# A change to a kernel

A Trainium2 kernel in raw Bass. Each change is traced through the code before it is run; then its result is given, and at the end why.

## The inputs

From the reference program:

~~~python
D_MODEL = 1024
BATCH = 1
SEQ = 1024
DEPTH = 2
GRID_W = 64
CTX_LEN = 256
N_EVEN = (DEPTH + 1) // 2
N_ODD = DEPTH // 2
N_MOD = 6
EPS = 1e-6
POOL_WINDOWS = (2, 4, 8, 16)
N_POOL = 4
POOL_GROUP = 3 * D_MODEL // 16
POOL_WIDTH = N_POOL * POOL_GROUP
FOURIER_WIDTH = D_MODEL // 4
AB_WIDTH = POOL_WIDTH + FOURIER_WIDTH
HEAD_DIM = 64
N_Q_HEADS = D_MODEL // 128
N_KV_HEADS = N_Q_HEADS // 4
GQA_GROUP = N_Q_HEADS // N_KV_HEADS
WINDOW = 128
BLOCK = 128
ROPE_THETA = 10000.0
RWKV_HEADS = D_MODEL // 128
RWKV_WIDTH = RWKV_HEADS * HEAD_DIM
DECAY_LORA = 64
AAA_LORA = 64
GATE_LORA = 128
GN_EPS = 64e-5
ATT_WIDTH = N_Q_HEADS * HEAD_DIM
KV_WIDTH = N_KV_HEADS * HEAD_DIM
CD_SIZES = (ATT_WIDTH, KV_WIDTH, KV_WIDTH, 3 * RWKV_WIDTH, DECAY_LORA, AAA_LORA, GATE_LORA)
CD_WIDTH = 2560
CD_OUT = ATT_WIDTH + RWKV_WIDTH
D_FF = 2816
kernel_name = 'hybrid_pool_fourier_swa_rwkv7_dit'
~~~

The reference program's inputs, by name, type and shape:

~~~text
x: float32 [1, 1024, 1024]
c: float32 [1, 1024]
ctx: float32 [1, 256, 1024]
c_ctx: float32 [1024]
ada_w: float32 [2, 1024, 6144]
ada_b: float32 [2, 6144]
norm1: float32 [2, 1024]
norm2: float32 [2, 1024]
ffn_up: float32 [2, 1024, 5632]
ffn_conv: float32 [2, 3, 5632]
ffn_down: float32 [2, 2816, 1024]
ab_w_in: float32 [1, 1024, 1024]
pool_w: float32 [1, 4, 192, 192]
pool_scale: float32 [1, 768]
fourier_w: float32 [1, 256, 256]
ab_w_out: float32 [1, 1024, 1024]
cd_w_in: float32 [1, 1024, 2560]
q_norm: float32 [1, 64]
k_norm: float32 [1, 64]
attn_sink: float32 [1, 8]
rwkv_conv: float32 [1, 3, 1536]
rwkv_w0: float32 [1, 2, 512]
rwkv_w2: float32 [1, 2, 64, 512]
rwkv_a0: float32 [1, 2, 512]
rwkv_a2: float32 [1, 2, 64, 512]
rwkv_k_k: float32 [1, 512]
rwkv_k_a: float32 [1, 512]
rwkv_r_k: float32 [1, 8, 64]
rwkv_lnx_w: float32 [1, 512]
rwkv_lnx_b: float32 [1, 512]
rwkv_g_up: float32 [1, 128, 512]
cd_w_out: float32 [1, 1024, 1024]
~~~

## The kernel

This version passes the check below. Parts that the changes do not touch are left out, as marked.

~~~python
import numpy as np
import concourse.bass as bass
from concourse import mybir
ALU = mybir.AluOpType
ACT = mybir.ActivationFunctionType
AX = mybir.AxisListType
F32 = mybir.dt.float32
F32R = mybir.dt.float32r
P = 128
D = 1024
KT = D // P
SEQ = 1024
# ... lines 13 to 33 left out
class Kernel:
    def __init__(self, nc, a, out):
# ... lines 36 to 38 left out
        self.sems = []
# ... lines 40 to 58 left out
        self.eye = place("eye", [P, P], F32)
        self.eye2 = place("eye2", [P, P // 2], F32)
# ... lines 61 to 65 left out
        self.ps = nc.psum_tensor("ps", [P, 2, 4, 512], F32).__enter__()
# ... lines 67 to 72 left out
    def sem(self, name):
        sem = self.nc.alloc_semaphore(name)
        self.sems.append(sem)
        return sem
    def phase_over(self):
        self.nc.clear_and_free_semaphores(self.sems)
        self.nc.all_engine_barrier(sem_only=True)
        self.sems = []
# ... lines 81 to 92 left out
class Weights:
    def __init__(self, K, name, dram, nblk):
        self.K, self.dram, self.nblk = K, dram, nblk
# ... lines 96 to 107 left out
    def divide_one(self, pool, raw, slot, nth, turn, to=None):
        K = self.K
        hi, lo = to or (K.whi[:, slot, :], K.wlo[:, slot, :])
        pool.wait_ge(self.loaded[raw], 16 * (turn + 1))
# ... lines 112 to 116 left out
    mm = None
# ... lines 118 to 123 left out
def bank_cols(K, slot, cols=COLS):
# ... lines 125 to 132 left out
        mm = pe.matmul(bank[32 * j:32 * j + 32, :], K.cond[:, k, :], piece[:, i * 512:(i + 1) * 512],
                       start=k == 0, stop=k == KT - 1)
# ... lines 135 to 137 left out
        mm = pe.transpose(bank[:, b * P:(b + 1) * P], row[:, b * P:(b + 1) * P], K.eye[:, :])
# ... lines 139 to 146 left out
def gains_of(dve, K, n, conds=(0, 1)):
# ... lines 148 to 158 left out
        self.K, self.n = K, n
# ... lines 160 to 168 left out
    def bank(self, c):
        return self.K.ps[:, c % 2, 3, :]
# ... lines 171 to 176 left out
        return sum(1 for i in range(8 * c + k) if i % 8 in self.POOL_KS)
# ... lines 178 to 180 left out
        K = self.K
# ... lines 182 to 263 left out
        mm = pe.matmul(K.ps[:, slot, c, 0:width], wt[:, s, w], x[:, k, at:at + width],
                       start=start and n == 0, stop=stop and n == 2)
    return mm
class TokenNorm(NormStream):
    def __init__(self, K, n, n_chunks, added, t_at=None):
        self.K, self.n, self.added = K, n, added
# ... lines 270 to 319 left out
def start_phase(K):
    nc, a = K.nc, K.a
    K.za = K.place("za", [P, 6, PW], F32, at=K.s_at)
    K.zb = K.place("zb", [P, 2, NT], F32, at=K.s_at + 4 * 6 * PW)
# ... lines 324 to 328 left out
    K.dft_g = K.place("dft_g", [P, 2, 512], F32, at=K.ring_at + 8320)
# ... lines 330 to 341 left out
    rows_done, row_out, turned, mod_done, gains = [K.sem(f"ada_{x}") for x in (
# ... lines 343 to 351 left out
    with nc.Block() as block:
# ... lines 353 to 380 left out
        def _(pool):
# ... lines 382 to 385 left out
            pool.memset(K.eye[:, :], 0.0).then_inc(eye0, 1)
# ... lines 387 to 402 left out
        def _(act):
# ... lines 404 to 414 left out
            act.copy(row[:, :], K.ps[:, 0, 0, :]).then_inc(row_out, 1)
# ... lines 416 to 421 left out
            def evict(m):
                act.wait_ge(done, m + 1)
                z = bank_cols(K, m % 2)
                if m < 6:
                    act.copy(K.za[:, m, ZA_AT[0]:ZA_AT[0] + SEQ], z[:, 0:SEQ])
                    act.copy(K.za[:, m, ZA_AT[1]:ZA_AT[1] + CTX], z[:, SEQ:NT]).then_inc(stored, 1)
                else:
                    act.copy(K.zb[:, m - 6, :], z).then_inc(stored, 1)
            act.wait_ge(zeroed, 3)
            for m in range(KT):
                if m == 2:
                    for half in range(2):
                        act.wait_ge(g_done, half + 1)
                        act.copy(K.dft_g[:, half, :], K.ps[:, 1, 3, :]).then_inc(g_out, 1)
                evict(m)
                if m == 3:
                    act.wait_ge(piece_used, 16)
                    act.copy(row2[:, :], K.ps[:, 0, 3, :]).then_inc(row_out, 1)
                if m == 6:
                    act.wait_ge(piece_used, 32)
                    act.copy(row2[:, :], K.ps[:, 0, 3, :]).then_inc(row_out, 1)
        @block.tensor
        def _(pe):
# ... lines 445 to 455 left out
            ada_turn(pe, K, K.ps[:, 0, 1, :], row).then_inc(turned, 1)
# ... lines 457 to 483 left out
            for m in range(2, KT):
                pe.wait_ge(W.split, m + 1)
                pe.wait_ge(stored, m - 1)
                for k in range(KT):
# ... lines 488 to 495 left out
                    if m in (4, 7) and k == 5:
# ... lines 497 to 501 left out
                        ada_turn(pe, K, K.ps[:, 1, 3, :], row2).then_inc(turned, 1)
# ... lines 503 to 506 left out
        def _(dve):
# ... lines 508 to 511 left out
            dve.wait_ge(turned, 1)
# ... lines 513 to 531 left out
            dve.tensor_tensor(K.eye2[:, :], K.eye[:, 0:64], K.eye[:, 64:128], ALU.add).then_inc(gains, 1)
# ... lines 533 to 549 left out
            def quad_mods(quad):
                dve.wait_ge(turned, quad + 1)
# ... lines 552 to 566 left out
class OutProduct:
    def __init__(self, K, tag, dram, layer, n_chunks, y_dram):
        self.K, self.dram, self.layer, self.y_dram = K, dram, layer, y_dram
# ... lines 570 to 583 left out
        K = self.K
# ... lines 585 to 591 left out
        K = self.K
# ... lines 593 to 608 left out
        K = self.K
# ... lines 610 to 617 left out
    def round_y(self, act, c, k):
# ... lines 619 to 622 left out
        act.copy(self.K.uhi[:, k, x], self.y[k][:, x]).then_inc(self.y_hi, 1)
    def split_y(self, dve, c, k):
        K = self.K
# ... lines 626 to 630 left out
        K = self.K
# ... lines 632 to 652 left out
        K, norm = self.K, self.norm
# ... lines 654 to 702 left out
class InProduct:
    STEPS = {(1, 5): [0], (1, 6): [1], (1, 7): [2], (2, 0): [3], (2, 2): [4], (2, 4): [5], (2, 6): [6], (2, 7): [7]}
    def __init__(self, K, end_added):
        self.K = K
# ... lines 707 to 740 left out
        K, W, norm = self.K, self.W, self.norm
# ... lines 742 to 764 left out
    def act(self, act):
        K, norm, st, rc = self.K, self.norm, self.st, self.K.S("rconv")
# ... lines 767 to 778 left out
        for m in range(ZT + 1):
# ... lines 780 to 792 left out
            elif m == 18:
                act.activation(st[0:64, m % 3, :], z[0:64, :], ACT.Tanh)
                act.copy(st[64:128, m % 3, :], z[64:128, :]).then_inc(self.ready, 1)
            elif m == 19:
                act.activation(o, z, ACT.Sigmoid).then_inc(self.ready, 1)
            else:
                act.copy(o, z).then_inc(self.ready, 1)
# ... lines 800 to 812 left out
        K, norm, st, rc = self.K, self.norm, self.st, self.K.S("rconv")
# ... lines 814 to 827 left out
        self.K = K
# ... lines 829 to 852 left out
        K = self.K
# ... lines 854 to 861 left out
def ffn_phase(K, tag, dram, layer, cols, segs, y_dram=None, out=None):
# ... lines 863 to 905 left out
    with nc.Block() as block:
# ... lines 907 to 920 left out
        def _(pool):
            all_ks = [(c, k) for c in range(len(cols)) for k in norm.POOL_KS]
            def up(g, par):
# ... lines 924 to 929 left out
                for q in range(4):
# ... lines 931 to 938 left out
                    turn = (2 * g if is_early(g) else 3 * g - 1) + q // 2
# ... lines 940 to 1124 left out
def pool_fourier_phase(K):
    nc, a = K.nc, K.a
    za, zb = K.za, K.zb
    HALF = SEQ // 2
# ... lines 1129 to 1149 left out
    with nc.Block() as block:
# ... lines 1151 to 1228 left out
        def _(act):
            for t in range(NPQ):
                act.wait_ge(pq_done, t + 1)
                n = 256 if t == FT4 else 512
                act.copy(PQ[:, t, 0:n], K.ps[:, 1, t % 3, 0:n]).then_inc(pq_out, 1)
            for n, m in enumerate(order):
# ... lines 1235 to 1240 left out
                if m >= 6:
                    act.copy(even[:, m - 6, :], K.ps[:, 0, 2 * (m - 6), :])
                    act.copy(yt[:, HALF:HALF + 1], K.ps[:, 1, m - 6, CTX:CTX + 1])
                    act.copy(yt[:, SEQ:NT], K.ps[:, 1, m - 6, 0:CTX]).then_inc(y_out, 1)
# ... lines 1245 to 1264 left out
def attention_phase(K):
# ... lines 1266 to 1306 left out
    eye = K.place("att_eye", [P, P], F32R, at=K.ring_at + 13824)
# ... lines 1308 to 1311 left out
    S = lambda n: K.sem("att_" + n)
# ... lines 1313 to 1316 left out
    fac_done, normed, turned, cos_done, sin_done, roped = [
        S(x) for x in ("factor", "normed", "turned", "cos", "sin", "roped")]
# ... lines 1319 to 1321 left out
        S(x) for x in ("scored", "maxed", "topped", "exp", "ds", "es", "den", "rden")]
    p_turned, p_act, p_dve, pv_done, rs_done, y_done = [
        S(x) for x in ("p_turned", "p_act", "p_dve", "pv", "rs", "y")]
# ... lines 1325 to 1330 left out
    bank = lambda n: K.ps[:, n // 4, n % 4, :]
# ... lines 1332 to 1376 left out
    with nc.Block() as block:
# ... lines 1378 to 1406 left out
        def _(pool):
# ... lines 1408 to 1419 left out
            def low_of(c, blocks):
# ... lines 1421 to 1425 left out
                for hh in range(1 if c in (3, Q10B) else 2):
                    pool.wait_ge(q_hi, 2 * q_seq(c) + hh + 1)
                    src, dst = slice(64 * hh, 64 * hh + 64), slice(64 - 64 * hh, 128 - 64 * hh)
# ... lines 1429 to 1461 left out
        def _(pe):
# ... lines 1463 to 1477 left out
            def turn(c):
                g, x, col, w = chunk(c)
                if x == 2:
                    pe.wait_ge(normed, k_seq(c) + 1)
                else:
                    pe.wait_ge(q_in[x], 16 * (g + 1))
                pe.matmul(turn_ps(c), rot if x == 2 else rotq[:, :], X[:, x_at(x, col):x_at(x, col) + w],
                          start=True, stop=True).then_inc(turned, 1)
# ... lines 1486 to 1628 left out
        def _(act):
# ... lines 1630 to 1643 left out
            def high(c):
# ... lines 1645 to 1650 left out
                if x == 2:
                    act.copy(khi[:, g, col:col + w], X[:, r]).then_inc(k_hi, 1)
# ... lines 1653 to 1655 left out
                for hh in range(2):
                    q = slice(64 * hh, 64 * hh + 64)
                    act.copy(qs[q, 2 * x + hh, col:col + w], X[q, r]).then_inc(q_hi, 1)
# ... lines 1659 to 1675 left out
            def p_copy(b, j):
# ... lines 1677 to 1682 left out
                act.copy(pT[:, t % RING, :, :].rearrange("p h c -> p (h c)"), pt_ps(t)).then_inc(p_act, 1)
            def spread_out(b):
# ... lines 1685 to 1687 left out
                act.copy(rs[:, :], rs_ps).then_inc(rs_done, 1)
# ... lines 1689 to 1734 left out
        def _(dve):
# ... lines 1736 to 1740 left out
            def rope(c):
# ... lines 1742 to 1744 left out
                dve.wait_ge(turned, n + 1)
# ... lines 1746 to 1752 left out
            def low_of(c):
# ... lines 1754 to 1760 left out
                for hh in ((1,) if c in (3, Q10B) else (0, 1)):
                    dve.wait_ge(q_hi, 2 * q_seq(c) + hh + 1)
                    src, dst = slice(64 * hh, 64 * hh + 64), slice(64 - 64 * hh, 128 - 64 * hh)
                    dve.tensor_tensor(qs[dst, 2 * x + hh, col:col + w], X[src, r], qs[src, 2 * x + hh, col:col + w],
# ... lines 1765 to 1810 left out
            dve.tensor_copy(eye[:, :], K.eye[:, :]).then_inc(consts, 1)
# ... lines 1812 to 1849 left out
CL = 64
NC = NT // CL
NL = SEQ // CL
# ... lines 1853 to 1855 left out
TILES = PAIRS * TOK
RGROUPS = TILES // 2
LV = 5
NS = 3
GAP = 5
STAGES = 5 + 2 * LV
GN_EPS = 64e-5
class Rwkv:
    def __init__(self, K):
        self.K = K
        self.at, self.low = K.u_at, K.w_at
        keep, low = self.keep, self.low_keep
        self.AZ = K.place("rw_az", [P, NS, 4, P], F32, at=K.ring_at)
        self.PX = K.place("rw_px", [P, NS, 4, CL], F32, at=K.ring_at + 6144)
        self.M = K.place("rw_m", [P, NS, 4, CL], F32, at=K.ring_at + 12288)
        self.TS = low("ts", [P, NS, 22, CL])
        self.XX = low("x", [P, NS, 2, 4, CL])
        self.TW = low("tw", [P, NS, 4, P])
        self.XT0 = keep("xt0", [P, NS, 4, CL])
        self.ar = keep("ar", [P, 3, 2, 2, 2, P])
        self.beta = keep("beta", [P, 3, 2, 256])
        self.kappa = keep("kappa", [P, 3, 2, 256])
        self.v = keep("v", [P, 3, 256])
        self.G = keep("G", [P, 2, NC, CL])
        self.HP = keep("HP", [P, 2, NC, CL])
# ... lines 1881 to 1885 left out
        self.S = keep("S", [P, 2, 2, CL])
# ... lines 1887 to 1903 left out
        self.mask = keep("mask", [P, 3, 2, CL])
        self.level = keep("level", [P, 2 + 2 * LV, CL])
# ... lines 1906 to 1919 left out
        return t
    def low_keep(self, name, shape):
        t = self.K.place("rw_" + name, shape, F32, at=self.low)
        self.low += -(-4 * int(np.prod(shape[1:])) // 32) * 32
        assert self.low <= self.K.u_at, name
        return t
def rwkv_phase(K):
    nc, a = K.nc, K.a
    R = Rwkv(K)
# ... lines 1929 to 1936 stand in the diff
    v_in = sems("v_in", 3)
    stored = sems("stored", 2)
    (const_in, tail_in, eyes, one_set, halves, b1_ready, b1_read, b2_ready, b2_read, s_init, sg_done, kk2_done,
     c_done, cx_done, e_done, pend_done, x_done, km_done, inv_done, akk_done, scaled, sum_done, bp_done,
     be_done, squared, inv_v_done, shifted, moved, move_out, read, read_out, fin, y_early_in) = [K.sem("rw_" + n) for n in (
         "const_in", "tail_in", "eyes", "one_set", "halves", "b1_ready", "b1_read", "b2_ready", "b2_read",
         "s_init", "sg_done", "kk2_done", "c_done", "cx_done", "e_done", "pend_done", "x_done", "km_done",
         "inv_done", "akk_done", "scaled", "sum_done", "bp_done", "be_done", "squared", "inv_v_done", "shifted",
         "moved", "move_out", "read", "read_out", "fin", "y_early_in")]
    both = [(c, hp) for hp in range(2) for c in range(2)]
    HALF = [slice(0, 64), slice(64, 128)]
# ... lines 1948 to 1957 left out
    def latents_upto(g):
        return sum(latent_group(x) for x in range(g + 1))
# ... lines 1960 to 1962 left out
    FIRST, DRAIN, LAST = -2 * GAP, 5 * TILES + 10, 5 * TILES + 33
    def tile_at(k, age):
        i = k // GAP - age
        return (i, k % GAP + GAP * age) if 0 <= i < TILES else None
    def follow(k):
        i, e = (k - 16) // GAP, (k - 16) % GAP
        return (i // TOK, 2 * (i % TOK) + e // 2) if k >= 16 and i < TILES and e in (0, 2) else None
    def trail(k):
# ... lines 1971 to 1973 left out
        i, e = (k - 1) // GAP - TOK, (k - 1) % GAP
# ... lines 1975 to 1997 left out
        return tail_at(k, 0) is not None or tail_at(k, 2) is not None
    def scans(k):
        return [] if k >= DRAIN else [(which, p, n) for which, x in ((0, follow(k)), (1, trail(k))) if x is not None
                for p, n in [x] if n >= 1]
    def last_steps(k):
        n = k - DRAIN
        return ([(0, NC - 2 + n)] if n < 2 else []) + ([(1, 4 + n)] if 4 + n < NC else [])
    LAST_STEPS = [x for k in range(DRAIN, LAST) for x in last_steps(k)]
# ... lines 2006 to 2017 stand in the diff
    def uses_b2(k):
        g, r = prep(k)
        return g is not None and (r in LORA or r == SUMS or r == GATE and latent_group(g)) or tail_at(k, 1) is not None
    def direction(which, p):
        return p % 2 if which == 0 else 1 - p % 2
# ... lines 2023 to 2039 stand in the diff
    def spread_read(g):
        return b1_after(slot_of(g, SPREAD))
    def sums_read(g):
        return b2_after(slot_of(g, SUMS))
    def bonus_read(g):
        return b1_after(slot_of(g, BONUS))
    def gate_read(g):
        while not latent_group(g):
# ... lines 2048 to 2060 left out
    def at(kind, h, d):
        return kind + 2 * d + h
# ... lines 2063 to 2068 left out
    STARTS = {x: n + 1 for n, x in enumerate(sorted([(w, p) for w in range(2) for p in range(PAIRS)],
                                                    key=lambda x: start_slot(*x)))}
    def bank(s, b):
        return K.ps[:, s // 2, 2 * (s % 2) + b, :]
    def banks(s):
        return K.ps[:, s // 2, 2 * (s % 2):2 * (s % 2) + 2, :]
    B1, B2 = K.ps[:, 1, 2, :], K.ps[:, 1, 3, :]
    def units(ap):
        return ap.rearrange("p (h d) c -> p h d c", h=2)
    def over_heads(m):
        return m.rearrange("p (o d) c -> p o d c", o=1).to_broadcast([P, 2, 2, CL])
    def both_ways(x):
        return x.rearrange("p (o c) -> p o c", o=1).to_broadcast([P, 2, 256])
    def y_turns(s, turn):
        return sum(latent(token_tile(i)) for i in range(s, s + NS * turn, NS))
    SIDE = [slice(0, 64), slice(64, 128)]
    with nc.Block() as engines:
        @engines.sync
        def _(sp):
# ... lines 2088 to 2108 left out
            for g in range(RGROUPS):
                if g + 2 < RGROUPS:
                    sp.wait_ge(be_done, g + 1)
                    sp.wait_ge(bp_done, latents_upto(g))
                    if g:
                        sp.wait_ge(b2_read, gate_read(g))
                    load(g + 2)
                if g + 3 < RGROUPS:
                    i = 2 * g + 1
                    sp.wait_ge(turned[i % NS], i // NS + 1)
# ... lines 2119 to 2129 left out
            while done < 4 * PAIRS:
                p, j = done // 4, done % 4 + 1
                if done == 4 * PAIRS - 4:
                    i = TILES - 1
                    sp.wait_ge(o_out[i % NS], i // NS + 1)
                    sp.wait_ge(o_done[(i - 1) % NS], (i - 1) // NS + 1)
# ... lines 2136 to 2145 left out
        def _(pool):
# ... lines 2147 to 2154 left out
            pool.memset(R.one[:, 0, 0::CL], 0.0).then_inc(one_set, 1)
            pool.memset(R.one[:, 1, CL - 1::CL], 0.0).then_inc(one_set, 1)
# ... lines 2157 to 2160 left out
            for k in range(FIRST, LAST):
                g, r = prep(k)
                if g is not None and r == SUMS:
                    pool.wait_ge(b2_read, sums_read(g))
                    pool.tensor_tensor(R.inv[:, :], R.ss[:, :], R.expo[:, :], ALU.pow).then_inc(inv_done, 1)
                t = tail_at(k, 1)
                if t is not None:
                    n = tails_before(*t)
                    pool.wait_ge(b2_read, var_read(n))
                    pool.tensor_tensor(R.inv_v[:, :], R.sv[:, :], R.expo[:, :], ALU.pow).then_inc(inv_v_done, 1)
        @engines.tensor
        def _(pe):
            def spread(inv):
                for tl in range(2):
                    for h in range(2):
                        mm = pe.matmul(B1[HALF[h], 256 + tl * P:256 + (tl + 1) * P],
                                       inv[:, 2 * tl + h:2 * tl + h + 1].to_broadcast([P, 64]), K.eye[:, :],
# ... lines 2178 to 2183 left out
            def background(k):
                g, r = prep(k)
                if uses_b1(k):
                    pe.wait_ge(b1_read, B1_USED[k])
                    if lora_before(k) is not None:
                        pe.wait_ge(b2_read, b2_after(lora_before(k)))
                    for which, p, n in scans(k):
# ... lines 2191 to 2195 left out
                        pe.wait_ge(o_out[i % NS], i // NS + 1)
# ... lines 2197 to 2200 left out
                        if latent(t):
                            for q in SIDE:
                                mm = pe.matmul(B1[q, 128 + which * 64:192 + which * 64], R.S[q, which, n % 2, :],
                                               R.Q[q, d, c * CL:(c + 1) * CL], start=True, stop=True)
# ... lines 2205 to 2221 left out
            def last_scans(k):
                if k == DRAIN:
                    pe.wait_ge(b1_read, B1_USED[DRAIN])
                    for i in range(TILES - NS, TILES):
                        pe.wait_ge(o_out[i % NS], i // NS + 1)
                        pe.wait_ge(y_out[i % NS], y_turns(i % NS, i // NS + 1))
                for which, n in last_steps(k):
# ... lines 2229 to 2235 left out
                            mm = pe.matmul(bank(2 - 2 * which, n % 2)[q, 0:64], R.G[q, d, c, :], R.S[q, which, n % 2, :],
                                           start=True, stop=True)
                        mm.then_inc(moved, 1)
                    if (which, n - 1 - which) in LAST_STEPS:
                        pe.wait_ge(read_out, LAST_STEPS.index((which, n - 1 - which)) + 1)
                    for q in SIDE:
                        mm = pe.matmul(bank(1, n % 2)[q, 0:64] if which else bank(2, 1)[q, 0:64], R.S[q, which, n % 2, :],
                                       R.Q[q, d, c * CL:(c + 1) * CL], start=True, stop=True)
                    mm.then_inc(read, 1)
# ... lines 2245 to 2251 stand in the diff
                        pe.wait_ge(const_in, 32)
                        pe.wait_ge(b1_read, B1_USED[k])
                        for part, side in ((0, 0), (1, 1), (0, 1), (1, 0)):
                            to = (B2[:, 0:256], B1[:, 256:512])[part]
                            mm = pe.matmul(to[SIDE[side], :], R.mats[SIDE[part], g // 5, way, 64 * side:64 * side + 64],
                                           R.wal[SIDE[part], g % 2, :], start=True, stop=True)
                    if g is not None and r == SUMS:
                        pe.wait_ge(kk2_done, g + 1)
                        pe.wait_ge(one_set, 8)
                        for tl in range(2):
                            mm = pe.matmul(B2[:, 2 * tl:2 * tl + 2], R.kk2[:, tl * P:(tl + 1) * P], R.heads[:, :],
                                           start=True, stop=True)
                    t = tail_at(k, 1)
                    if t is not None:
                        pe.wait_ge(squared, tails_before(*t) + 1)
                        for tl in range(2):
                            mm = pe.matmul(B2[:, 8 + 2 * tl:10 + 2 * tl], R.sq[:, tl * P:(tl + 1) * P], R.heads[:, :],
                                           start=True, stop=True)
                    if g is not None and r == GATE and latent_group(g):
                        n = sum(1 for x in range(g % 2, g + 1, 2) if latent_group(x))
                        pe.wait_ge(gl_in[g % 2], 16 * n)
                        mm = pe.matmul(B2[:, 0:256], R.mats[:, g // 5, 2, :], R.gl[:, g % 2, :], start=True, stop=True)
                    mm.then_inc(b2_ready, 1)
            def tile_step(k, age):
                i, n = tile_at(k, age)
                s, turn, t = i % NS, i // NS, token_tile(i)
                g, tl = i // 2, t % 2
                b0, b1 = bank(s, 0), bank(s, 1)
                ar = R.ar[:, g % 3, tl]
                def toks(c):
                    return slice(tl * P + 64 * c, tl * P + 64 * c + 64)
                if n == 0:
                    if turn:
                        pe.wait_ge(o_out[s], turn)
                        pe.wait_ge(y_out[s], y_turns(s, turn))
# ... lines 2287 to 2300 stand in the diff
                        for d in range(2):
                            halves_of = ar[:, d, :, :].rearrange("p m (c x) -> p (m c) x", c=2)
                            for c, hp in both:
                                to = bank(s, hp)[HALF[c], kind * 256:(kind + 1) * 256].rearrange("p (m d x) -> p d m x", m=2, d=2)
                                mm = pe.matmul(to[:, d], src[HALF[hp], g % 3, d, toks(c)],
                                               halves_of[HALF[hp], c ^ d:3 + c:2 + c - (c ^ d), :], start=True, stop=True)
                    mm.then_inc(pairs[s], 1)
                elif n == 2:
                    pe.wait_ge(masked[s], turn + 1)
                    pe.wait_ge(xt0_out[s], turn + 1)
                    for d in range(2):
# ... lines 2312 to 2322 stand in the diff
                        pe.wait_ge(z_out[s], turn + 1)
                    for h in range(2):
                        for c in range(2):
                            for d in range(2):
                                xt = XX[HALF[c], s, side(j - 1, h, d), h, :] if j else XT0[HALF[c], s, 2 * h + d, :]
# ... lines 2328 to 2343 stand in the diff
                        return q, XX[HALF[q], s, side(j - 1, h, d) if j else h, 2 + c, :], PX[HALF[q], s, 2 * c + h, :]
                    for h, d in HD:
                        for c in range(2):
                            q, x, px = operands(h, d, c)
                            to = c ^ d if j == LV - 1 else c
                            mm = pe.matmul(bank(s, q)[HALF[to], P + h * CL:P + (h + 1) * CL], x, px,
                                           start=True, stop=True)
                    if j < LV - 1:
                        for c in range(2):
                            for h, d in HD:
                                q, x, px = operands(h, d, c)
                                to = side(j + 1, h, d)
                                mm = pe.matmul(bank(s, q)[HALF[to], 256 + c * CL:256 + (c + 1) * CL], px, x,
                                               start=True, stop=True)
                    mm.then_inc(sq_done[s], 1)
                    if n == ZSTEP:
                        for h, d in HD:
                            for c in range(2):
                                mm = pe.matmul(bank(s, c)[HALF[c ^ d], 384 + h * CL:384 + (h + 1) * CL],
                                               TS[HALF[c], s, at(KA, h, d), :], TS[HALF[c], s, VALUE + h, :],
                                               start=True, stop=True)
                        mm.then_inc(z_done[s], 1)
                elif n == 3 + 2 * LV:
                    pe.wait_ge(xt_out[s], LV * (turn + 1))
                    for h, d in HD:
                        for c in range(2):
                            mm = pe.matmul(bank(s, d)[HALF[c], h * P:(h + 1) * P], XX[HALF[c ^ d], s, d, h, :],
                                           AZ[HALF[c ^ d], s, 2 * h + d, :], start=True, stop=True)
                    mm.then_inc(w_done[s], 1)
                else:
                    pe.wait_ge(w_out[s], turn + 1)
                    for d in range(2):
                        for c, hp in both:
                            gq = bank(s, c)[HALF[hp], d * P:(d + 1) * P]
                            to, x = (gq, BR + 1) if latent(t) else (gq[:, 0:CL], 1)
                            to = to.rearrange("p (k c) -> p k c", c=CL)
                            mm = pe.matmul(to, TW[HALF[c], s, 2 * d + hp, 0:64],
                                           TS[HALF[c], s, at(BETA, hp, d):at(BETA, hp, d) + x:BR, :], start=True, stop=True)
                        for c, hp in both:
                            pe.matmul(bank(s, c)[HALF[hp], 256 + d * CL:256 + (d + 1) * CL], TS[HALF[c], s, at(KAPPA, hp, d), :],
                                      TS[HALF[c], s, VALUE + hp, :], start=True, stop=False)
                        for c, hp in both:
                            mm = pe.matmul(bank(s, c)[HALF[hp], 256 + d * CL:256 + (d + 1) * CL],
                                           TS[HALF[c], s, at(BETA, hp, d), :], TW[HALF[c], s, 2 * d + hp, 64:128],
                                           start=False, stop=True)
                    if latent(t):
                        for d in range(2):
                            for c, hp in both:
                                pe.matmul(bank(s, c)[HALF[hp], 384:448], TS[HALF[c], s, VALUE + hp, :],
                                          TS[HALF[c], s, at(KR, hp, d), :], start=d == 0, stop=False)
                            for c, hp in both:
                                mm = pe.matmul(bank(s, c)[HALF[hp], 384:448], TW[HALF[c], s, 2 * d + hp, 64:128],
                                               TS[HALF[c], s, at(BR, hp, d), :], start=False, stop=d == 1)
                    mm.then_inc(o_done[s], 1)
            for k in range(FIRST, DRAIN):
                for what in PE_ORDER[k % 10]:
                    if what in AGES:
                        if tile_at(k, AGES.index(what)) is not None:
                            tile_step(k, AGES.index(what))
                    elif what == "b":
# ... lines 2404 to 2411 left out
        def _(act):
# ... lines 2413 to 2424 left out
            def lora(k):
                g, r = prep(k)
                if g is not None and r in LORA:
# ... lines 2428 to 2433 left out
                    act.wait_ge(b2_ready, b2_after(k))
                    act.activation(R.sg[:, way, :], B2[:, 0:256], ACT.Tanh, bias=R.der[:, p, way:way + 1], scale=0.5)
                    act.activation(R.ta[:, way, :], B1[:, 256:512], ACT.Tanh, bias=R.der[:, p, 2 + way:3 + way],
                                   scale=0.5).then_inc(b2_read, 1)
                    act.wait_ge(b2_read, b2_after(k))
                    act.activation(R.sg[:, way, :], R.sg[:, way, :], ACT.Copy, bias=0.5, scale=0.5).then_inc(sg_done, 1)
            def sums(k):
                g, r = prep(k)
                t = tail_at(k, 1)
                if g is not None and r == SUMS or t is not None:
                    act.wait_ge(b2_ready, b2_after(k))
                    if t is not None:
# ... lines 2446 to 2449 left out
                        ins = act.activation(R.sv[:, :], B2[:, 8:12], ACT.Identity, bias=R.geps[:, 0:1], scale=1.0 / 64)
                    if g is not None and r == SUMS:
                        ins = act.activation(R.ss[:, :], B2[:, 0:4], ACT.Identity, bias=K.epsc[:, 0:1])
                    ins.then_inc(b2_read, 1)
# ... lines 2454 to 2462 left out
            def decays(k):
                g, r = prep(k)
                if g is not None and r == 4:
                    p = g // 5
                    at = group_cols(g) // CL
# ... lines 2468 to 2470 left out
                    act.activation(R.pend[:, p % 2, 0, at:at + 4], R.c[:, 0, CL - 1::CL], ACT.Exp, scale=-DECAY)
                    act.activation(R.pend[:, p % 2, 1, at:at + 4], R.c[:, 1, 0::CL], ACT.Exp,
# ... lines 2473 to 2475 left out
            def gates(k):
                g, r = prep(k)
                if g is not None and r == GATE and latent_group(g):
                    at = group_cols(g)
                    act.wait_ge(b2_ready, b2_after(k))
# ... lines 2481 to 2483 left out
                    act.copy(R.gate[:, p % 2, at:at + 256], B2[:, 0:256]).then_inc(b2_read, 1)
            def centred(k):
                t = tail_at(k, 0)
                if t is not None:
                    n = tails_before(*t)
                    act.wait_ge(b1_read, centre_read(n))
                    act.activation(R.sq[:, :], R.yc[:, n % 2, :], ACT.Square).then_inc(squared, 1)
            def tile_step(k, age):
                i, n = tile_at(k, age)
                s, turn, t = i % NS, i // NS, token_tile(i)
# ... lines 2494 to 2507 stand in the diff
                    if n == ZSTEP:
                        act.wait_ge(z_done[s], turn + 1)
                    w = 2 if j == LV - 1 else 4
                    act.copy(XX[:, s, :, 0:w, :].rearrange("p b u c -> p b (u c)"),
                             banks(s)[:, :, P:P + w * CL]).then_inc(xt_out[s], 1)
                    if n == ZSTEP:
                        for q in range(2):
                            z = banks(s)[HALF[q], ::-1 if q else 1, 384:512]
                            ins = act.copy(AZ[HALF[q], s, :, 64:128].rearrange("p (h d) c -> p d h c", d=2),
                                           z.rearrange("p d (h c) -> p d h c", h=2))
                        ins.then_inc(z_out[s], 1)
                elif n == 3 + 2 * LV:
                    act.wait_ge(w_done[s], turn + 1)
                    act.copy(TW[:, s].rearrange("p (b i) c -> p b (i c)", b=2), banks(s)[:, :, 0:256]).then_inc(w_out[s], 1)
                elif n == 4 + 2 * LV and latent(t):
                    act.wait_ge(o_out[s], turn + 1)
# ... lines 2524 to 2528 left out
                    act.copy(R.Y[:, t * P:(t + 1) * P].rearrange("p (c x) -> p c x", c=2),
                             banks(s)[:, :, 384:448]).then_inc(y_out[s], 1)
            for k in range(FIRST, DRAIN):
                for what in ACT_ORDER[k % 10]:
                    if what in AGES:
                        if tile_at(k, AGES.index(what)) is not None:
                            tile_step(k, AGES.index(what))
                    elif what == "q":
                        squares(k)
                    elif what == "l":
                        lora(k)
                    elif what == "s":
                        sums(k)
                    elif what == "k":
                        keys(k)
                    elif what == "d":
                        decays(k)
                    elif what == "g":
# ... lines 2547 to 2553 left out
        def _(dve):
            eye = K.eye2[:, :].rearrange("p (o c) -> p o c", o=1).to_broadcast([P, NS * 4, CL])
            for x in (M, XT0):
                ins = dve.tensor_copy(x[:, :, :, :].rearrange("p s u c -> p (s u) c"), eye)
            ins.then_inc(eyes, 1)
            def background(k):
                g, r = prep(k)
                for which, x in ((0, follow(k)), (1, trail(k))):
                    if x is not None and x[1] == 0:
                        d = direction(which, x[0])
                        i = TOK * x[0] + ORDER[x[0] % 2].index(ORDER[d][0])
                        dve.wait_ge(o_out[i % NS], i // NS + 1)
# ... lines 2566 to 2571 left out
                for which, p, n in scans(k):
# ... lines 2573 to 2575 left out
                    if n < NC - 1:
                        dve.wait_ge(o_out[i % NS], i // NS + 1)
                        ins = dve.scalar_tensor_tensor(R.S[:, which, (n + 1) % 2, :], B1[:, which * 64:which * 64 + 64],
                                                 R.pend[:, p % 2, d, c:c + 1], R.HP[:, d, c, :], ALU.mult, ALU.add)
                for which, p, n in scans(k):
# ... lines 2581 to 2583 left out
                    if latent(t):
                        dve.wait_ge(y_out[i % NS], y_turns(i % NS, i // NS + 1))
                        y = R.Y[:, c * CL:(c + 1) * CL]
# ... lines 2587 to 2611 left out
            def last_scans(k):
                for which, n in last_steps(k):
# ... lines 2614 to 2624 left out
                    y = R.Y[:, c * CL:(c + 1) * CL]
                    dve.tensor_tensor(y, y, bank(1, n % 2)[:, 0:64] if which else bank(2, 1)[:, 0:64],
                                      ALU.add).then_inc(read_out, 1)
            def finish(k):
# ... lines 2629 to 2638 left out
                dve.wait_ge(b2_read, gate_read(5 * p + t[1]))
                dve.tensor_tensor(z, z, R.gate[:, p % 2, at:at + 256], ALU.mult).then_inc(fin, 1)
            def prepare(k):
# ... lines 2642 to 2665 left out
                if r == 5:
                    dve.wait_ge(e_done, 3 * g + 1)
                    if g >= 3:
                        i = 2 * (g - 3) + 1
                        for x in (i - 1, i):
                            dve.wait_ge(o_out[x % NS], x // NS + 1)
                    chunks = lambda x: x.rearrange("p t (c x) -> p t c x", c=2)
                    pairs_of = lambda x: x.rearrange("p (t c x) -> p t c x", t=2, c=2)
                    for d in range(2):
                        ins = dve.tensor_tensor(chunks(R.ar[:, g % 3, :, d, 0, :])[:, :, ::-1 if d else 1, :],
# ... lines 2676 to 2679 left out
                    dve.tensor_tensor(R.kappa[:, g % 3], R.km[:, :, :], R.c[:, :, :], ALU.mult).then_inc(scaled, 1)
                if r == 6:
                    dve.wait_ge(r_in[b], 16 * (g // 2 + 1))
                    dve.tensor_tensor(R.ar[:, g % 3, :, :, 1, :], tiles(R.e1[:, :, :]), tiles(both_ways(R.r_in[:, b, :])),
# ... lines 2684 to 2690 left out
                if r == 7:
                    dve.wait_ge(akk_done, g + 1)
                    dve.scalar_tensor_tensor(R.beta[:, g % 3], R.ta[:, :, :], -0.5, R.c[:, :, :], ALU.mult,
                                             ALU.mult).then_inc(be_done, 1)
            def tile_step(k, age):
                i, n = tile_at(k, age)
                s, turn, t = i % NS, i // NS, token_tile(i)
                b0, b1 = bank(s, 0), bank(s, 1)
                if n == 1:
                    dve.wait_ge(pairs[s], turn + 1)
                    dve.wait_ge(tail_in, 32)
                    dve.tensor_tensor(TS[:, s, BR:BR + 12, :].rearrange("p (q h) c -> p h q c", h=2),
                                      banks(s)[:, :, 128:512].rearrange("p h (q c) -> p h q c", c=CL),
                                      R.mask[:, :, :, :].rearrange("p (o k) d c -> p o (k d) c", o=1)
                                      .to_broadcast([P, 2, 6, CL]), ALU.mult).then_inc(masked[s], 1)
                    dve.copy_predicated(units(XT0[:, s]), over_heads(R.level[:, 0:2, :]).bitcast(mybir.dt.uint32),
                                        banks(s)[:, :, 0:128].rearrange("p h (d c) -> p h d c", d=2)
                                        ).then_inc(xt0_out[s], 1)
                elif n == 2:
                    dve.wait_ge(crossed[s], turn + 1)
                    dve.copy_predicated(units(M[:, s]), over_heads(R.mask[:, 1, ::-1, :]).bitcast(mybir.dt.uint32),
                                        banks(s)[:, :, 0:P].rearrange("p h (d c) -> p h d c", d=2)).then_inc(m_out[s], 1)
                elif 3 <= n < 3 + 2 * LV and n % 2 == 1:
                    j = (n - 3) // 2
                    dve.wait_ge(p_done[s], LV * turn + j + 1)
                    dve.tensor_tensor(PX[:, s].rearrange("p (b h) c -> p b h c", b=2),
                                      banks(s)[:, :, 0:128].rearrange("p b (h c) -> p b h c", h=2),
                                      R.level[:, 2 + 2 * j:4 + 2 * j, :].rearrange("p (o h) c -> p o h c", o=1)
                                      .to_broadcast([P, 2, 2, CL]), ALU.mult).then_inc(p_out[s], 1)
                elif n == 4 + 2 * LV:
                    c0, p, g = 2 * t, i // TOK, i // 2
                    gq = banks(s)[:, :, 0:256].rearrange("p c (d x) -> p d c x", d=2)
                    hp = banks(s)[:, :, 256:384].rearrange("p c (d x) -> p d c x", d=2)
                    dve.wait_ge(o_done[s], turn + 1)
                    dve.wait_ge(pend_done, g + 1)
                    dve.tensor_tensor(R.G[:, :, c0:c0 + 2, :], gq[:, :, :, 0:64],
                                      K.eye2[:, :].rearrange("p (o q c) -> p o q c", o=1, q=1)
                                      .to_broadcast([P, 2, 2, 64]), ALU.add)
                    ins = dve.tensor_tensor(R.HP[:, :, c0:c0 + 2, :], hp,
                                            R.pend[:, p % 2, :, c0:c0 + 2].rearrange("p d (c o) -> p d c o", o=1)
                                            .to_broadcast([P, 2, 2, 64]), ALU.mult)
                    if latent(t):
                        ins = dve.tensor_tensor(
                            R.Q[:, :, t * P:(t + 1) * P].rearrange("p d (c x) -> p d c x", c=2),
                            gq[:, :, :, 64:128],
                            R.ar[:, g % 3, t % 2, :, 1, :].rearrange("p d (c x) -> p d c x", c=2), ALU.add)
# ... lines 2737 to 2762 left out
def build(nc, a, out):
    K = Kernel(nc, a, out)
    K.z = nc.dram_tensor("z_scratch", (ZT, P, NT), F32, kind="Internal").ap()
    K.y = nc.dram_tensor("y_scratch", (KT, P, SEQ), F32, kind="Internal").ap()
# ... lines 2767 to 2772 left out
    for f in phases[:STOP]:
        f()
        if K.sems:
# ... lines 2776 to 2848 left out
def _constants(arr, f):
# ... lines 2850 to 2867 left out
    src, dst = (np.arange(P) % CL)[:, None], np.arange(CL)[None, :]
# ... lines 2869 to 2871 left out
        before = src < dst if way == 0 else src > dst
# ... lines 2873 to 2905 left out
~~~

## The check

Each version is built for the chip and then run in the instruction-level simulator with its race detector on. The run must end, and the outputs must be finite and agree with the reference within bounds. A version can fail by a data race, a semaphore race, a deadlock, NaN or inf, wrong values, a read of memory that it has not written, or a refusal by the build. The simulator fills memory that was never written with NaN and refuses most reads of bytes that still belong to an earlier tile. The race detector takes semaphore waits and drains, with what follows from them, as order. Queue order serves between TensorE's matmuls and transposes, except in the row-tile case below; on another engine it does not order a compute instruction's write after an earlier compute instruction's read, whatever the distance. It also counts as data races, when nothing orders them, two engines on one PSUM bank and 32-partition quadrant, reads included; two matmuls from different row tiles of one tiling mode into one bank and quadrant; and two Pool instructions in which different Q7 cores both read or both write the same 16 partitions, the cores being counted from each operand's start partition. A wait on an engine's compute instruction covers its earlier compute instructions. Most reads of SBUF or PSUM bytes last written under another tensor's name are refused, padding included.

## Change 1, to the kernel above

~~~diff
--- before.py
+++ after.py
@@ -1929,8 +1929,8 @@
     TS, AZ, M, PX, TW, XT0, XX = R.TS, R.AZ, R.M, R.PX, R.TW, R.XT0, R.XX
     def sems(name, n=NS):
         return [K.sem(f"rw_{name}{s}") for s in range(n)]
-    turned, tm_out, pairs, masked, xt0_out, crossed, m_out = [sems(n) for n in (
-        "turned", "tm_out", "pairs", "masked", "xt0_out", "crossed", "m_out")]
+    turned, tm_out, pairs, masked, xt0_out, crossed, m_out, x0_out = [sems(n) for n in (
+        "turned", "tm_out", "pairs", "masked", "xt0_out", "crossed", "m_out", "x0_out")]
     p_done, p_out, sq_done, xt_out, z_done, z_out, w_done, w_out, o_done, o_out, y_out = [sems(n) for n in (
         "p_done", "p_out", "sq_done", "xt_out", "z_done", "z_out", "w_done", "w_out", "o_done", "o_out", "y_out")]
     kwa_in, r_in, gl_in = [sems(n, 2) for n in ("kwa_in", "r_in", "gl_in")]
@@ -2006,12 +2006,6 @@
     LAST_MOVES = [x for x in LAST_STEPS if x[1] < NC - 1]
     def uses_b1(k):
         return bool(b1_job(k) or [x for x in scans(k) if x[2] < NC - 1 or latent(ORDER[direction(x[0], x[1])][x[2] // 2])])
-    def turn_at(k):
-        for age in range(NS):
-            x = tile_at(k, age)
-            if x is not None and x[1] == 3:
-                return x
-        return None
     def side(j, h, d):
         return d ^ h if j % 2 else d
     ZSTEP = 8
@@ -2023,17 +2017,13 @@
     B1_USED, B2_USED = {}, {}
     for k in range(FIRST, LAST):
         B1_USED[k] = sum(uses_b1(x) for x in range(FIRST, k))
-        B2_USED[k] = sum(uses_b2(x) + (turn_at(x) is not None) for x in range(FIRST, k))
+        B2_USED[k] = sum(uses_b2(x) for x in range(FIRST, k))
     def start_slot(which, p):
         return (50 * p + 16, 0) if which == 0 else (50 * (p + 1) + 1, 1)
     def b1_after(k):
         return B1_USED[k] + 1
-    def b2_rows(k):
-        return B2_USED[k] + (turn_at(k) is not None)
     def b2_after(k):
-        return b2_rows(k) + uses_b2(k)
-    def x_read(i):
-        return B2_USED[GAP * i + 3] + 1
+        return B2_USED[k] + uses_b2(k)
     def lora_before(k):
         slots = [slot_of(g, r) for g in range(RGROUPS) for r in LORA]
         return max([x for x in slots if x < k], default=None)
@@ -2245,7 +2235,7 @@
             def rows(k):
                 g, r = prep(k)
                 if uses_b2(k):
-                    pe.wait_ge(b2_read, b2_rows(k))
+                    pe.wait_ge(b2_read, B2_USED[k])
                     if g is not None and r in LORA:
                         way = LORA.index(r)
                         pe.wait_ge(kwa_in[g % 2], 32 * (g // 2 + 1))
@@ -2287,14 +2277,16 @@
                     pe.wait_ge(be_done, g + 1)
                     pe.wait_ge(v_in[g % 3], 16 * (g // 3 + 1))
                     pe.wait_ge(eyes, 1)
-                    flat = banks(s).rearrange("p b c -> p (b c)")
+                    def turn(x, src):
+                        for c, hp in both:
+                            mm = pe.matmul(bank(s, hp)[HALF[c], x * CL:(x + 1) * CL], src(hp, c), K.eye2[HALF[hp], :],
+                                           start=True, stop=True)
+                        return mm
                     for d in range(2):
-                        pe.transpose(flat[:, d * P:(d + 1) * P], ar[:, d, 0, :], K.eye[:, :])
-                        for kind, src in enumerate((R.beta, R.kappa)):
-                            pe.transpose(flat[:, 256 * (1 + kind) + d * P:256 * (1 + kind) + (d + 1) * P],
-                                         src[:, g % 3, d, tl * P:(tl + 1) * P], K.eye[:, :])
-                    mm = pe.transpose(flat[:, 768:896], R.v[:, g % 3, tl * P:(tl + 1) * P], K.eye[:, :])
-                    mm.then_inc(turned[s], 1)
+                        turn(d, lambda hp, c: ar[HALF[hp], d, 0, HALF[c]])
+                        turn(2 + d, lambda hp, c: R.beta[HALF[hp], g % 3, d, toks(c)])
+                        turn(4 + d, lambda hp, c: R.kappa[HALF[hp], g % 3, d, toks(c)])
+                    turn(6, lambda hp, c: R.v[HALF[hp], g % 3, toks(c)]).then_inc(turned[s], 1)
                 elif n == 1:
                     pe.wait_ge(tm_out[s], turn + 1)
                     for kind, src in enumerate((R.beta, R.kappa)):
@@ -2312,11 +2304,16 @@
                         for c, hp in both:
                             mm = pe.matmul(bank(s, hp)[HALF[c], d * CL:(d + 1) * CL], ar[HALF[hp], d, 0, HALF[c ^ d]],
                                            R.beta[HALF[hp], g % 3, d, toks(c)], start=True, stop=True)
+                    for h in range(2):
+                        for c, d in both:
+                            mm = pe.matmul(bank(s, c)[HALF[d], 256 + h * CL:256 + (h + 1) * CL],
+                                           XT0[HALF[c], s, 2 * h + d, :], K.eye2[HALF[c], :], start=True, stop=True)
                     mm.then_inc(crossed[s], 1)
                 elif n < 3 + 2 * LV and n % 2 == 1:
                     j = (n - 3) // 2
                     if j == 0:
                         pe.wait_ge(m_out[s], turn + 1)
+                        pe.wait_ge(x0_out[s], turn + 1)
                     else:
                         pe.wait_ge(xt_out[s], LV * turn + j)
                     if n == ZSTEP + 1:
@@ -2328,16 +2325,8 @@
                                 mm = pe.matmul(bank(s, c)[HALF[side(j, h, d)], h * CL:(h + 1) * CL],
                                                M[HALF[c], s, 2 * h + d, :], xt, start=True, stop=True)
                     mm.then_inc(p_done[s], 1)
-                    if j == 0:
-                        pe.wait_ge(b2_read, B2_USED[k])
-                        for h in range(2):
-                            mm = pe.transpose(B2[:, 256 + h * P:256 + (h + 1) * P],
-                                              XT0[:, s, 2 * h:2 * h + 2, :].rearrange("p d c -> p (d c)"), K.eye[:, :])
-                        mm.then_inc(b2_ready, 1)
                 elif n < 3 + 2 * LV:
                     j = (n - 4) // 2
-                    if j == 0:
-                        pe.wait_ge(b2_read, x_read(i))
                     pe.wait_ge(p_out[s], LV * turn + j + 1)
                     def operands(h, d, c):
                         q = side(j, h, d)
@@ -2494,14 +2483,14 @@
                 b0, b1 = bank(s, 0), bank(s, 1)
                 if n == 0:
                     act.wait_ge(turned[s], turn + 1)
-                    act.copy(AZ[:, s, :, 0:64].rearrange("p (h d) c -> p d h c", d=2),
-                             b0[:, 0:256].rearrange("p (d h c) -> p d h c", d=2, h=2))
-                    act.copy(TS[:, s, 0:10, :].rearrange("p k c -> p (k c)"),
-                             banks(s).rearrange("p b c -> p (b c)")[:, 256:896]).then_inc(tm_out[s], 1)
-                elif n == 3:
-                    act.wait_ge(b2_ready, B2_USED[k] + 1)
-                    act.copy(XX[:, s, :, 2:4, :].rearrange("p h c x -> p h (c x)"),
-                             B2[:, 256:512].rearrange("p (h c) -> p h c", h=2)).then_inc(b2_read, 1)
+                    act.copy(AZ[:, s, :, 0:64].rearrange("p (h d) c -> p h d c", d=2),
+                             banks(s)[:, :, 0:128].rearrange("p h (d c) -> p h d c", d=2))
+                    act.copy(TS[:, s, 0:10, :].rearrange("p (k h) c -> p h k c", h=2),
+                             banks(s)[:, :, 128:448].rearrange("p h (k c) -> p h k c", c=CL)).then_inc(tm_out[s], 1)
+                elif n == 2:
+                    act.wait_ge(m_out[s], turn + 1)
+                    act.copy(XX[:, s, :, 2:4, :].rearrange("p h c x -> p c h x"),
+                             banks(s)[:, :, 256:384].rearrange("p c (h x) -> p c h x", h=2)).then_inc(x0_out[s], 1)
                 elif 3 < n < 3 + 2 * LV and n % 2 == 0:
                     j = (n - 4) // 2
                     act.wait_ge(sq_done[s], LV * turn + j + 1)
~~~

### Trace

1. The diff, hunk by hunk.
- Hunk 1 adds the semaphore list `x0_out` (three semaphores).
- Hunks 2 and 3 remove `turn_at`, `b2_rows` and `x_read`. `B2_USED` now counts `uses_b2` only, and `b2_after(k)` is `B2_USED[k] + uses_b2(k)`.
- Hunk 4: `rows` waits on `b2_read >= B2_USED[k]`.
- Hunk 5, PE `n == 0`: seven full transposes become 28 matmuls of 64 by 64 against `K.eye2`, into `bank(s, hp)` columns 0:448, through a nested `def turn(x, src)`.
- Hunk 6, PE `n == 2`: eight new matmuls read `XT0` and write `bank(s, c)` columns 256:384 before `crossed`. Step 3 gains a wait on `x0_out`.
- Hunk 7 removes the transposes into `B2` at `j == 0`, with the waits on `b2_read` at steps 3 and 4 and one `b2_ready` increment.
- Hunk 8, ACT: new views for `AZ` and `TS` at `n == 0`. The `XX[:, s, :, 2:4, :]` copy moves from step 3 to step 2, waits on `m_out`, and increments `x0_out`.

2. Does the new name `turn` collide with an existing one? PE's `tile_step` begins with `s, turn, t = i % NS, i // NS, token_tile(i)`, so `turn` is a local integer. The `def turn(x, src):` sits inside `if n == 0:` and rebinds that local when it executes.
- The uses printed in that branch, `if turn:`, `pe.wait_ge(o_out[s], turn)` and `y_turns(s, turn)`, all come before the `def`.
- After the `def` only calls follow, then `.then_inc(turned[s], 1)`.
- Each call of `tile_step` handles one `n` and assigns `turn` afresh, so `turn + 1` in the other branches is an integer.
- The lambdas are called inside `turn` at once, so `d` holds its current value.

The shadowing ends with the call and breaks nothing.

3. Step 0 values. A matmul gives `lhsT.T @ rhs`. `eye2[HALF[hp], :]` is a 64 by 64 identity in each half, because `eye2 = eye[:, 0:64] + eye[:, 64:128]`. So `bank(s, hp)[HALF[c], x*64:(x+1)*64]` receives the transposed block with the tokens of half `c` of the source on partitions and head `hp` chosen by the bank.
- The old layout had tokens `(c, x)` on partitions and `(h, ch)` on columns.
- `AZ`: the old index was `2h + d`, from columns `(d h c)`. The new one is `2h + d`, from bank `h` and column block `d` (x = 0, 1). These agree.
- `TS`: the old rows 0:10 were beta `2d + h`, kappa `4 + 2d + h` and v `8 + h`. The new view `(k h)` gives row `2k + h`, with k = 0..4 from columns 128:448, that is x = 2..6: beta d0, beta d1, kappa d0, kappa d1, v. The rows are the same.
- 448 − 128 = 320 = 5 × 64.

4. Step 0 row tiles. The row tile follows `HALF[hp]` and the bank follows `hp`, so rows 0:63 write only `bank(s, 0)` and rows 64:127 only `bank(s, 1)`. For s = 2 those are `ps[:, 1, 0]` and `ps[:, 1, 1]`, apart from `B1` and `B2`.
- The previous tile in the slot is covered by `pe.wait_ge(o_out[s], turn)` and the `y_out` wait. These follow `o_done`, so its matmuls are complete.
- Step 1 writes `bank(s, hp)` after `tm_out`.
- Both operands start at `HALF[hp]`, are fp32 and lie in SBUF, as the tile position requires.
- Every matmul has `start=True, stop=True`, so cleared bits harm no open group.

5. Step 2, the new matmuls. `both` is `[(c, hp) for hp ... for c ...]`, so `for c, d in both` runs over (0,0), (1,0), (0,1), (1,1). The row tile is `HALF[c]` and the bank is `c`. The existing matmuls of the step use row `HALF[hp]` into bank `hp`. Bank 0 therefore sees only row tile 0 and bank 1 only row tile 64, and the cross-row case does not arise.
- `XT0` is read after `pe.wait_ge(xt0_out[s], turn + 1)`.
- Columns 256:384 held the step 1 scores. DVE read them before `masked`, which is also waited on.
- The next write of `XT0[:, s]` comes at the next tile's step 1, after `pairs`, a later PE increment.

6. Step 2 values. The old transpose of `XT0[:, s, 2h:2h+2, :]` put `(d, y)` on partitions and `(c, x)` on columns of block `h`, giving `XX[(d,y), s, h, 2+c, x] = XT0[(c,x), 2h+d, y]`. The new matmul writes `XT0[HALF[c], 2h+d].T` to bank `c`, partitions `HALF[d]`, block `h`. The copy pairs `p c h x` on both sides, so `XX[(d,y), h, 2+c, x]` gets the same element. All 128 partitions of both banks are written in columns 256:384.

7. Can ACT and DVE read the same bank together? The Trainium skill, page "PSUM — Partial Sum Buffer", counts two readers on one bank and quadrant as a collision.
- DVE's step 2 read carries `m_out`, and ACT waits with `act.wait_ge(m_out[s], turn + 1)`. This also brings in `crossed`.
- PE's step 3 writes the banks only after `pe.wait_ge(x0_out[s], turn + 1)`. DVE's step 3 read follows `p_done`.
- Counts: tile 0 has s = 0 and value 1, tile 3 has s = 0 and value 2, and each tile increments once.

8. Overwriting `XX[:, s, :, 2:4]`. The previous tile's PE reads precede its `w_done`, which ACT waited on, and its ACT writes precede `xt_out`. That chains through PE to `crossed` and then `m_out`. The reader is step 4, which lost the `x_read` wait. The `x0_out` wait at step 3 comes earlier on PE and replaces it.

9. Deadlock within a slot. ACT's step 2 waits on DVE's step 2, which waits on PE's step 2.
- Ages in one slot carry n = r, r + 5 and r + 10, so step 2 shares a slot with steps 7 and 12.
- PE's step 7 waits on `xt_out` from step 6, and step 12 waits on `p_out` from step 11. Both come from the previous slot.
- PE's step 3 waits on `x0_out` from the previous slot.
- The other new cross-engine waits run PE, then DVE, then ACT.
- A cycle needs PE or DVE to wait, ahead of step 2, on ACT work queued after the copy in the same slot. `ACT_ORDER`, `PE_ORDER` and the DVE order are left out, so this cannot be traced fully.

10. `B2` accounting. Each removed tile step took away one `b2_ready` and one `b2_read` increment, and `B2_USED` drops by the same amount. `rows` now waits for every earlier `B2` reader, and ACT waits for `b2_after(k)`.
- The removed PE wait on `b2_read >= B2_USED[k]` also ordered later PE writes to `B1` after ACT's LORA read of `B1[:, 256:512]`.
- `background` closes that directly with `pe.wait_ge(b2_read, b2_after(lora_before(k)))`.
- `last_scans` writes `bank(...)` only in its printed lines.
- No printed line still calls a removed function.

11. Semaphore count. Three are added. The printed lists total 57 + 6 + 3 + 2 + 33 = 101, against the 256 on the core, of which some are reserved.

12. Forecast. No printed line shows a fault. The riskiest new access is ACT's read of columns 256:384 of the tile's own banks. It is closed on the DVE side by `act.wait_ge(m_out[s], turn + 1)` and on the PE side by `pe.wait_ge(x0_out[s], turn + 1)`. The remaining risks are an order that rode on the removed `b2_read` waits and the unseen slot orders. The version is expected to pass.

Verdict before the run: it passes the check (chance of passing: 77 in 100).

### Result

The version passed the check. It also gave the right result on a Trainium2 chip.

## Why change 1 passed

A near version failed with a data race:

~~~text
PsumBankConflict: PSUM bank conflict (core 0): Activation READ(ps) and the earlier DVE READ(ps) both use PSUM bank 0, partitions 0-31, and nothing orders them: the earlier instruction is DVE instruction #1115 and engine Activation is only synchronized with DVE instructions through #1113.
Prior Instruction I-25000 : DVE CopyPredicated wait:S[rw_crossed0]>=1 out=[dt.float32@rw_m_11239_set:[[768, 128], [1, 256]]] in=[dt.uint32@rw_mask_11273_set+192:[[384, 128], [0, 2], [-64, 2], [1, 64]], dt.float32@ps_set:[[4096, 128], [512, 2], [1, 128]]]  update:S[rw_m_out0]++1
[cut]
~~~

From that version to this one:

~~~diff
--- before.py
+++ after.py
@@ -2489,5 +2489,5 @@
                              banks(s)[:, :, 128:448].rearrange("p h (k c) -> p h k c", c=CL)).then_inc(tm_out[s], 1)
                 elif n == 2:
-                    act.wait_ge(crossed[s], turn + 1)
+                    act.wait_ge(m_out[s], turn + 1)
                     act.copy(XX[:, s, :, 2:4, :].rearrange("p h c x -> p c h x"),
                              banks(s)[:, :, 256:384].rearrange("p c (h x) -> p c h x", h=2)).then_inc(x0_out[s], 1)
~~~

The most exposed place is ACT's step 2 copy out of `banks(s)[:, :, 256:384]`. The change moved it from `B2` into the tile's own banks, where DVE's step 2 `copy_predicated` reads `banks(s)[:, :, 0:P]`. The columns are disjoint, but the Trainium skill, page "PSUM — Partial Sum Buffer", states that two engines on one bank and quadrant collide, read against read and at disjoint columns included. The check counts the same pair as a race.

The near version had `act.wait_ge(crossed[s], turn + 1)`. DVE waits on the same `crossed`, so both readers were released together. The message names the DVE side: I-25000, `wait:S[rw_crossed0]>=1`, `update:S[rw_m_out0]++1`, bank 0, partitions 0-31, with Activation synchronized only through #1113, short of #1115. The Activation instruction is cut from the message and is likely that copy, whose wait is the only line that differs.

With `act.wait_ge(m_out[s], turn + 1)` the copy starts after that DVE read completes, and it inherits `crossed` through it. `pe.wait_ge(x0_out[s], turn + 1)` then holds step 3's matmuls, and through `p_done` DVE's next read, behind the copy. This version also gave the right result on a chip; no chip run of the near version is shown.

The trace in hindsight. Step 7 decided it: it applied the read-against-read rule and named the `m_out` wait. In step 9, DVE's step 11 does raise the `p_out` that PE's step 12 waits on, and ACT's step 6 the `xt_out` that PE's step 7 waits on. In step 11, the lists give (8 + 11) × 3 = 57, 6, 3, 2 and 33 names, which is 101. Steps 9 and 10 rested on left-out lines, the slot orders and parts of `last_scans`. The run settles both doubts: no deadlock, and no lost order from the removed `b2_read` waits.

To carry over. When a change moves a PSUM evacuation into a bank that another engine reads in the same step, check that the two reads are ordered, as here by the new reader's wait on the other reader's semaphore, and not only each behind the matmul. Disjoint columns of one bank and quadrant do not separate two engines.
